# Placement of the normalisation scratch in the PEER block's overlaid SBUF

A Trainium2 kernel in raw Bass, reviewed for correctness before it was run.

## The reference

~~~python
import math
import jax, jax.numpy as jnp
from jax import lax
import numpy as np
D_MODEL = 1024
BATCH = 1
SEQ = 512
DEPTH = 2
N_MEM = 256
D_MIX = D_MODEL
D_RWKV = D_MIX // 2
RW_HEAD = 64
RW_HEADS = D_RWKV // RW_HEAD
RW_W_RANK = 64
RW_A_RANK = 64
RW_G_RANK = 128
RW_V_RANK = 32
RW_SPLITS = [D_RWKV, 2 * D_RWKV, 3 * D_RWKV, 3 * D_RWKV + RW_W_RANK, 3 * D_RWKV + RW_W_RANK + RW_A_RANK]
RW_COLS = 3 * D_RWKV + RW_W_RANK + RW_A_RANK + RW_G_RANK
D_S5 = D_MIX - D_RWKV
S5_CH = 16
S5_GROUPS = D_S5 // S5_CH
S5_STATE = 64
D_IN = RW_COLS + D_S5
XA_HEADS = 4
XA_HEAD = D_MODEL // XA_HEADS
PEER_HEADS = 8
PEER_NKEYS = 128
PEER_N = PEER_NKEYS * PEER_NKEYS
PEER_DQ = 256
PEER_DHALF = PEER_DQ // 2
PEER_TOPK = 16
PEER_BLOCK = 128
RMS_EPS = 1e-6
GN_EPS = 64e-5
kernel_name = 'hybrid_rwkv7_s5_peer_memxattn'
def rmsnorm(x, g):
    xf = x.astype(jnp.float32)
    y = xf * lax.rsqrt(jnp.mean(xf * xf, axis=-1, keepdims=True) + RMS_EPS)
    return (y * g.astype(jnp.float32)).astype(x.dtype)
def token_shift(z):
    return jnp.pad(z[:, :-1], ((0, 0), (1, 0), (0, 0)))
def rwkv7_recurrence(r, decay, k, v, a_vec, b_vec):
    bsz, _, nh, n = r.shape
    def step(state, inp):
        r_t, w_t, k_t, v_t, a_t, b_t = inp
        sa = jnp.einsum('bhij,bhj->bhi', state, a_t)
        state = (state * w_t[:, :, None, :] + sa[..., :, None] * b_t[..., None, :]
                 + v_t[..., :, None] * k_t[..., None, :])
        return state, jnp.einsum('bhij,bhj->bhi', state, r_t)
    xs = tuple(jnp.swapaxes(t, 0, 1) for t in (r, decay, k, v, a_vec, b_vec))
    s0 = jnp.zeros((bsz, nh, n, n), jnp.float32)
    _, y = lax.scan(step, s0, xs)
    return jnp.swapaxes(y, 0, 1)
def rwkv7_mix(z, h, mu, w0, w2, a0, a2, g2, k_k, k_a, r_k, lnx_g, lnx_b, v_first, vres):
    f32 = jnp.float32
    bsz, s, _ = z.shape
    z = z + (token_shift(z) - z) * mu
    r, k, v, wd, ad, gd = jnp.split(z, RW_SPLITS, axis=-1)
    w = -jax.nn.softplus(-(w0 + jnp.tanh(wd) @ w2)) - 0.5
    decay = jnp.exp(-jnp.exp(w.astype(f32)))
    if vres is None:
        v_first = v
    else:
        v0, v1, v2 = vres
        v = v + (v_first - v) * jax.nn.sigmoid(v0 + (h @ v1) @ v2)
    a = jax.nn.sigmoid(a0 + ad @ a2)
    g = jax.nn.sigmoid(gd) @ g2
    def heads(t):
        return t.reshape(bsz, s, RW_HEADS, RW_HEAD).astype(f32)
    kk = heads(k * k_k)
    kk = kk / jnp.maximum(jnp.sqrt(jnp.sum(kk * kk, axis=-1, keepdims=True)), 1e-12)
    k = k * (1.0 + (a - 1.0) * k_a)
    rh, kh, vh, ah = heads(r), heads(k), heads(v), heads(a)
    y = rwkv7_recurrence(rh, heads(decay), kh, vh, -kk, kk * ah)
    mean = jnp.mean(y, axis=-1, keepdims=True)
    var = jnp.mean(jnp.square(y - mean), axis=-1, keepdims=True)
    y = ((y - mean) * lax.rsqrt(var + GN_EPS)).reshape(bsz, s, D_RWKV)
    y = y * lnx_g.astype(f32) + lnx_b.astype(f32)
    bonus = jnp.sum(rh * kh * r_k.astype(f32), axis=-1, keepdims=True) * vh
    out = (y + bonus.reshape(bsz, s, D_RWKV)) * g.astype(f32)
    return out.astype(z.dtype), v_first
def complex_affine_combine(e1, e2):
    a1r, a1i, b1r, b1i = e1
    a2r, a2i, b2r, b2i = e2
    ar = a2r * a1r - a2i * a1i
    ai = a2r * a1i + a2i * a1r
    wr, wi = a2r[:, None], a2i[:, None]
    br = wr * b1r - wi * b1i + b2r
    bi = wr * b1i + wi * b1r + b2i
    return ar, ai, br, bi
def s5_mix(u, a_re, a_im, log_dt, b_re, b_im, c_re, c_im, d_skip, glu_w, glu_b, out_g):
    f32 = jnp.float32
    bsz, s, _ = u.shape
    uf = u.astype(f32).reshape(bsz, s, S5_GROUPS, S5_CH)
    lam_re = jnp.minimum(a_re.astype(f32), -1e-4)
    lam_im = a_im.astype(f32)
    dt = jnp.exp(log_dt.astype(f32))[:, None]
    mag = jnp.exp(lam_re * dt)
    lb_re = mag * jnp.cos(lam_im * dt)
    lb_im = mag * jnp.sin(lam_im * dt)
    den = lam_re * lam_re + lam_im * lam_im
    c1_re = ((lb_re - 1.0) * lam_re + lb_im * lam_im) / den
    c1_im = (lb_im * lam_re - (lb_re - 1.0) * lam_im) / den
    br, bi = b_re.astype(f32), b_im.astype(f32)
    bb_re = c1_re[..., None] * br - c1_im[..., None] * bi
    bb_im = c1_re[..., None] * bi + c1_im[..., None] * br
    bu_re = jnp.einsum('bsgc,gpc->sbgp', uf, bb_re)
    bu_im = jnp.einsum('bsgc,gpc->sbgp', uf, bb_im)
    ar_seq = jnp.broadcast_to(lb_re, (s, S5_GROUPS, S5_STATE))
    ai_seq = jnp.broadcast_to(lb_im, (s, S5_GROUPS, S5_STATE))
    _, _, x_re, x_im = lax.associative_scan(complex_affine_combine, (ar_seq, ai_seq, bu_re, bu_im), axis=0)
    y = (jnp.einsum('sbgp,gcp->bsgc', x_re, c_re.astype(f32))
         - jnp.einsum('sbgp,gcp->bsgc', x_im, c_im.astype(f32)))
    y = y.reshape(bsz, s, D_S5) + d_skip.astype(f32) * uf.reshape(bsz, s, D_S5)
    y = jax.nn.gelu(y)
    y = y * jax.nn.sigmoid(y @ glu_w.astype(f32) + glu_b.astype(f32))
    return rmsnorm(y, out_g).astype(u.dtype)
def mem_cross_attention(h, m, wq, wk, wv, wo):
    bsz, s, _ = h.shape
    q = (h @ wq).reshape(bsz, s, XA_HEADS, XA_HEAD)
    k = (m @ wk).reshape(bsz, N_MEM, XA_HEADS, XA_HEAD)
    v = (m @ wv).reshape(bsz, N_MEM, XA_HEADS, XA_HEAD)
    sc = jnp.einsum('bshd,bmhd->bhsm', q, k).astype(jnp.float32) * (XA_HEAD ** -0.5)
    p = jax.nn.softmax(sc, axis=-1).astype(v.dtype)
    o = jnp.einsum('bhsm,bmhd->bshd', p, v).reshape(bsz, s, D_MODEL)
    return o @ wo
def peer_ffn(h, wq, keys, u_tab, v_tab):
    bsz, s, d = h.shape
    hb = h.reshape(-1, PEER_BLOCK, d)
    def block(hc):
        q = (hc @ wq).reshape(PEER_BLOCK, PEER_HEADS, 2, PEER_DHALF)
        sc = jnp.einsum('thcd,hckd->thck', q, keys).astype(jnp.float32)
        s1, i1 = lax.top_k(sc[:, :, 0], PEER_TOPK)
        s2, i2 = lax.top_k(sc[:, :, 1], PEER_TOPK)
        cand = (s1[..., :, None] + s2[..., None, :]).reshape(PEER_BLOCK, PEER_HEADS, PEER_TOPK * PEER_TOPK)
        cidx = (i1[..., :, None] * PEER_NKEYS + i2[..., None, :]).reshape(PEER_BLOCK, PEER_HEADS, PEER_TOPK * PEER_TOPK)
        top, pos = lax.top_k(cand, PEER_TOPK)
        eidx = jnp.take_along_axis(cidx, pos, axis=-1)
        gate = jax.nn.softmax(top, axis=-1)
        ue = jnp.take(u_tab, eidx, axis=0)
        act = jax.nn.gelu(jnp.einsum('thkd,td->thk', ue, hc).astype(jnp.float32))
        ve = jnp.take(v_tab, eidx, axis=0)
        return jnp.einsum('thk,thkd->td', (gate * act).astype(ve.dtype), ve)
    return lax.map(block, hb).reshape(bsz, s, d)
def setup_inputs(seed: int = 0) -> dict:
    key = jax.random.key(seed)
    ks = iter(jax.random.split(key, 48))
    L = DEPTH
    LV = max(DEPTH - 1, 0)
    f32 = jnp.float32
    def nrm(shape, scale):
        return scale * jax.random.normal(next(ks), shape, f32)
    def gain(shape):
        return 1.0 + nrm(shape, 0.02)
    def unif(shape, lo, hi):
        return jax.random.uniform(next(ks), shape, f32, lo, hi)
    n_idx = jnp.arange(S5_STATE, dtype=f32)
    return {
        'x': nrm((BATCH, SEQ, D_MODEL), 1.0),
        'mem': nrm((BATCH, N_MEM, D_MODEL), 1.0),
        'norm_mix': gain((L, D_MODEL)),
        'w_in': nrm((L, D_MODEL, D_IN), D_MODEL ** -0.5),
        'rw_mu': unif((L, RW_COLS), 0.0, 1.0),
        'rw_w0': unif((L, D_RWKV), -6.0, -1.0),
        'rw_w2': nrm((L, RW_W_RANK, D_RWKV), 0.3 * RW_W_RANK ** -0.5),
        'rw_a0': nrm((L, D_RWKV), 0.3),
        'rw_a2': nrm((L, RW_A_RANK, D_RWKV), 0.3 * RW_A_RANK ** -0.5),
        'rw_g2': nrm((L, RW_G_RANK, D_RWKV), RW_G_RANK ** -0.5),
        'rw_kk': 0.85 + nrm((L, D_RWKV), 0.02),
        'rw_ka': gain((L, D_RWKV)),
        'rw_rk': nrm((L, RW_HEADS, RW_HEAD), 0.1),
        'rw_v0': 1.0 + nrm((LV, D_RWKV), 0.1),
        'rw_v1': nrm((LV, D_MODEL, RW_V_RANK), D_MODEL ** -0.5),
        'rw_v2': nrm((LV, RW_V_RANK, D_RWKV), 0.3 * RW_V_RANK ** -0.5),
        'rw_lnx_g': gain((L, D_RWKV)),
        'rw_lnx_b': nrm((L, D_RWKV), 0.01),
        's5_a_re': -0.5 + nrm((L, S5_GROUPS, S5_STATE), 0.01),
        's5_a_im': math.pi * n_idx + nrm((L, S5_GROUPS, S5_STATE), 0.01),
        's5_log_dt': unif((L, S5_GROUPS), math.log(1e-3), math.log(1e-1)),
        's5_b_re': nrm((L, S5_GROUPS, S5_STATE, S5_CH), (2 * S5_CH) ** -0.5),
        's5_b_im': nrm((L, S5_GROUPS, S5_STATE, S5_CH), (2 * S5_CH) ** -0.5),
        's5_c_re': nrm((L, S5_GROUPS, S5_CH, S5_STATE), S5_STATE ** -0.5),
        's5_c_im': nrm((L, S5_GROUPS, S5_CH, S5_STATE), S5_STATE ** -0.5),
        's5_d': nrm((L, D_S5), 1.0),
        's5_glu_w': nrm((L, D_S5, D_S5), D_S5 ** -0.5),
        's5_glu_b': nrm((L, D_S5), 0.01),
        's5_out_g': gain((L, D_S5)),
        'w_out': nrm((L, D_MIX, D_MODEL), D_MIX ** -0.5),
        'norm_xa': gain((L, D_MODEL)),
        'norm_mem': gain((L, D_MODEL)),
        'xa_wq': nrm((L, D_MODEL, D_MODEL), D_MODEL ** -0.5),
        'xa_wk': nrm((L, D_MODEL, D_MODEL), D_MODEL ** -0.5),
        'xa_wv': nrm((L, D_MODEL, D_MODEL), D_MODEL ** -0.5),
        'xa_wo': nrm((L, D_MODEL, D_MODEL), D_MODEL ** -0.5),
        'norm_ffn': gain((L, D_MODEL)),
        'peer_wq': nrm((L, D_MODEL, PEER_HEADS * PEER_DQ), D_MODEL ** -0.5),
        'peer_keys': nrm((L, PEER_HEADS, 2, PEER_NKEYS, PEER_DHALF), PEER_DHALF ** -0.5),
        'peer_u': nrm((L, PEER_N, D_MODEL), D_MODEL ** -0.5),
        'peer_v': nrm((L, PEER_N, D_MODEL), PEER_HEADS ** -0.5),
        'norm_final': gain((D_MODEL,)),
    }
def reference(x, mem, norm_mix, w_in, rw_mu, rw_w0, rw_w2, rw_a0, rw_a2, rw_g2, rw_kk, rw_ka, rw_rk,
              rw_v0, rw_v1, rw_v2, rw_lnx_g, rw_lnx_b, s5_a_re, s5_a_im, s5_log_dt, s5_b_re, s5_b_im,
              s5_c_re, s5_c_im, s5_d, s5_glu_w, s5_glu_b, s5_out_g, w_out, norm_xa, norm_mem,
              xa_wq, xa_wk, xa_wv, xa_wo, norm_ffn, peer_wq, peer_keys, peer_u, peer_v, norm_final):
    v_first = None
    for l in range(DEPTH):
        h = rmsnorm(x, norm_mix[l])
        z = h @ w_in[l]
        z_rw, u_s5 = z[..., :RW_COLS], z[..., RW_COLS:]
        vres = None if l == 0 else (rw_v0[l - 1], rw_v1[l - 1], rw_v2[l - 1])
        y_rw, v_first = rwkv7_mix(z_rw, h, rw_mu[l], rw_w0[l], rw_w2[l], rw_a0[l], rw_a2[l], rw_g2[l],
                                  rw_kk[l], rw_ka[l], rw_rk[l], rw_lnx_g[l], rw_lnx_b[l], v_first, vres)
        y_s5 = s5_mix(u_s5, s5_a_re[l], s5_a_im[l], s5_log_dt[l], s5_b_re[l], s5_b_im[l],
                      s5_c_re[l], s5_c_im[l], s5_d[l], s5_glu_w[l], s5_glu_b[l], s5_out_g[l])
        x = x + jnp.concatenate([y_rw, y_s5], axis=-1) @ w_out[l]
        x = x + mem_cross_attention(rmsnorm(x, norm_xa[l]), rmsnorm(mem, norm_mem[l]),
                                    xa_wq[l], xa_wk[l], xa_wv[l], xa_wo[l])
        x = x + peer_ffn(rmsnorm(x, norm_ffn[l]), peer_wq[l], peer_keys[l], peer_u[l], peer_v[l])
    return rmsnorm(x, norm_final)
_drawn_inputs = setup_inputs
def setup_inputs(seed=0):
    import zlib
    import numpy as np
    out = dict(_drawn_inputs(seed))
    spreads = {}
    factors = {'rw_w2': 3.166,
     'rw_kk': 3.061,
     'rw_v0': 17.189,
     'rw_lnx_g': 2.769,
     'rw_lnx_b': 3.934,
     's5_a_re': 63.824,
     's5_glu_b': 4.47,
     'norm_xa': 4.951,
     'norm_mem': 4.515,
     'norm_final': 8.409,
     'rw_v1': 5.934,
     'rw_v2': 5.876,
     'norm_ffn': 2.792}
    for name, (base, spread) in spreads.items():
        noise = np.random.default_rng([zlib.crc32(name.encode()), seed]).standard_normal(out[name].shape)
        drawn = base * np.exp(spread * noise) if base else spread * noise
        out[name] = __import__('jax').numpy.asarray(drawn.astype(out[name].dtype))
    for name, factor in factors.items():
        out[name] = (out[name] * factor).astype(out[name].dtype)
    return out
~~~

## The kernel before

This version failed with a data race:

~~~text
RaceCondition: Single-core race (core 0)
WRITE(peer_h_245) without proper synchronization with prior op WRITE(keys_220) that updates keys_loaded to 16, but this WRITE only waited on keys_loaded >= 0. The prior op is SDMA packets on HWDGE queue of SP (qSPDynamicHW) engines 0,1,2,3,4,5,6,7,8,9,10,11,12,13,14,15 (#74 on engine 0).
Prior Instruction I-5675 :  SP DMACopy out=[dt.float32@keys_220_set:[[2048, 128], [1, 2048]]] in=[dt.float32@in_peer_keys_set:[[2048, 128], [1, 2048]]] queue=qSPDynamicHW mode=Copy oob_is_err=True cce_op=AluOpType.bypass single_packet=False ant_dge_precooked=True  update:S[keys_loaded]+=16
Current Instruction I-16475 : DVE TensorScalarPtr wait:S[vec_step]>=340 out=[dt.float32@peer_h_245_set:[[4096, 128], [1, 512]]] in=[dt.float32@xT_set:[[4096, 128], [1, 512]], dt.float32@vec_set+24:[[98, 128], [1, 1]], dt.float32@peer_rstd_248_set:[[512, 128], [1, 512]]] op0=AluOpType.mult reverse0=False op1=AluOpType.mult reverse1=False apply_transpose=False is_tensor_scalar_addr=False is_scalar_tensor_tensor=True is_tensor_tensor_scan=False negate_second_output=False  update:S[h_scaled]++1
~~~

Parts that the change does not touch are left out, as marked.

~~~python
import math
from contextlib import ExitStack
import concourse.bass as bass
from concourse import mybir
F32 = mybir.dt.float32
BF16 = mybir.dt.bfloat16
F32R = mybir.dt.float32r
ALU = mybir.AluOpType
ACT = mybir.ActivationFunctionType
AX = mybir.AxisListType
P = 128
D = 1024
KD = D // P
T = 512
DEPTH = 2
N_MEM = 256
D_HALF = 512
KH = D_HALF // P
RW_TILES = 14
IN_TILES = 18
HEADS, HEAD = 8, 64
CH = 64
NCH = T // CH
TB = T // P
S5_PAIRS = 16
S5_C = 16
SC = 8
SN = T // SC
XA_HEADS, XA_HEAD = 4, 256
PH, NKEY, TOPK = 8, 128, 16
HALF_KEYS = NKEY // 2
RMS_EPS, GN_EPS = 1e-6, 64e-5
DECAY_SCALE = -math.exp(-0.5)
TWO_PI_HI, TWO_PI_LO = 6.28125, 2 * math.pi - 6.28125
PI_IN = 3.1415925
ROUND = 12582912.0
LOWEST = -3.0e38
VEC = {}
# ... lines 39 to 44 left out
NVEC = _at
FREEING = [f"{n}{b}" for b in range(2) for n in (
# ... lines 47 to 54 left out
class Program:
# ... lines 56 to 59 left out
    def counts(self, name):
        if name not in self.known:
            self.known[name] = Signal(self.ctx.enter_context(self.nc.semaphore(name)))
            self.known[name].base = int(name in FREEING)
        return self.known[name]
    def sbuf(self, name, shape, dt):
        self.made += 1
        return self.nc.sbuf_tensor(f"{name}_{self.made}", shape, dt)
    def psum(self, name, shape, dt):
        self.made += 1
        return self.nc.psum_tensor(f"{name}_{self.made}", shape, dt)
# ... lines 71 to 124 left out
def norm(pg, src, gain, dst, n):
    nc = pg.nc
    squared, summed, meaned, rooted = (pg.counts(s) for s in ("norm_squared", "norm_summed", "norm_meaned", "norm_rooted"))
    vec_step = pg.counts("vec_step")
    with ExitStack() as ctx:
        sq = ctx.enter_context(pg.sbuf("norm_sq", [P, KD, n], F32))
        root = ctx.enter_context(pg.sbuf("norm_root", [P, n], F32))
        rstd = ctx.enter_context(pg.sbuf("norm_rstd", [P, n], F32))
        ps = ctx.enter_context(pg.psum("norm_ps", [P, n], F32))
        block = ctx.enter_context(nc.Block())
        @block.scalar
        def _(act):
            for k in range(KD):
                act.activation(sq[:, k, :], src[:, k, :], ACT.Square).then_inc(squared.sem, 1)
            act.wait_ge(meaned.sem, meaned.at(1))
            act.activation(root[:, :], rstd[:, :], ACT.Sqrt).then_inc(rooted.sem, 1)
        @block.tensor
        def _(pe):
            for k in range(KD):
                pe.wait_ge(squared.sem, squared.at(k + 1))
                last = pe.matmul(ps[:, :], pg.c["ones"][:, :], sq[:, k, :], start=(k == 0), stop=(k == KD - 1))
            last.then_inc(summed.sem, 1)
        @block.vector
        def _(dve):
            link = linker(dve, vec_step)
            dve.wait_ge(summed.sem, summed.at(1))
            dve.tensor_scalar(rstd[:, :], ps[:, :], 1.0 / D, RMS_EPS, ALU.mult, ALU.add).then_inc(meaned.sem, 1)
            dve.wait_ge(rooted.sem, rooted.at(1))
            link(dve.reciprocal(rstd[:, :], root[:, :]))
            for k in range(KD):
                last = dve.scalar_tensor_tensor(out=dst[:, k, :], in0=src[:, k, :], scalar=gain[:, k:k + 1],
                                                in1=rstd[:, :], op0=ALU.mult, op1=ALU.mult)
            link(last)
    squared.passed(KD)
# ... lines 159 to 169 left out
def project(pg, weights, tiles, kt, rhs, n, dest, add=False, parts=None):
# ... lines 171 to 177 left out
    turns = tiles // 2
    with ExitStack() as ctx:
        def buf(name, shape, dt=F32R):
            return ctx.enter_context(pg.sbuf(name, shape, dt))
# ... lines 182 to 271 left out
def mixer(pg, layer):
    nc, dram = pg.nc, pg.dram
    def buf(own, name, shape):
        return own.enter_context(pg.sbuf(name, shape, F32))
    with ExitStack() as whole:
        mixT = buf(whole, "mixT", [P, KD, T])
        with ExitStack() as rw:
            v, rk, wag = buf(rw, "v", [P, KH, T]), buf(rw, "rk", [P, 2, KH, T]), buf(rw, "wag", [P, 2, T])
            h = buf(rw, "h", [P, KD, T])
            norm(pg, pg.xT, vec(pg, "norm_mix"), h, T)
            with ExitStack() as own:
                zb = buf(own, "zb", [P, IN_TILES, T + 1])
                project(pg, dram["w_in"][layer], IN_TILES, KD, h, T, zb[:, :, 1:T + 1])
# ... lines 285 to 299 left out
def token_shift(pg, layer, zb, rk, v, wag, mixT):
# ... lines 301 to 303 left out
    mu = vec(pg, "mu")
    with ExitStack() as ctx:
        diff = [ctx.enter_context(pg.sbuf(f"shift_diff{b}", [P, T], F32)) for b in range(2)]
        block = ctx.enter_context(nc.Block())
# ... lines 308 to 327 left out
def rwkv_prepare(pg, layer, rk, wag, h, r, mixT):
# ... lines 329 to 338 left out
    kinds = (["v"] if layer else []) + ["w", "a", "g"]
    with ExitStack() as ctx:
        def buf(name, shape):
            return ctx.enter_context(pg.sbuf(name, shape, F32))
# ... lines 343 to 471 left out
LEVELS = 5
TOK, GRAM, LOW = 1, 2, 3
INNER = lambda level: 2 + 2 * level
OUTER = lambda level: 3 + 2 * level
AKV, XZ, RQ, Y, FH = 14, 15, 16, 17, 18
BATCHES = 18
V_GRAM, V_LOW = 1, 2
V_INNER = lambda level: 1 + 2 * level
V_OUTER = lambda level: 2 + 2 * level
V_RQ, V_F = 13, 14
V_BATCHES = 14
A_TOK, A_AKV, A_XZ, A_Y, A_H = 1, 2, 3, 4, 5
A_BATCHES = 5
def rwkv_chunks(pg, r, st):
# ... lines 486 to 488 left out
    cleared, vec_step = pg.counts("chunk_cleared"), pg.counts("vec_step")
    with ExitStack() as ctx:
        def buf(name, shape):
            return [ctx.enter_context(pg.sbuf(f"{name}{g}", shape, F32)) for g in range(2)]
# ... lines 493 to 675 left out
def rwkv_states(pg, st):
    nc = pg.nc
    moved, stepped = pg.counts("state_multiplied"), pg.counts("state_stepped")
    y_summed, y_taken = pg.counts("y_summed"), pg.counts("y_taken")
    with ExitStack() as ctx:
        ps = [ctx.enter_context(pg.psum(f"state_ps{b}", [P, KH, P], F32)) for b in range(2)]
        yps = [ctx.enter_context(pg.psum(f"state_yps{t}", [P, T], F32)) for t in range(KH)]
# ... lines 683 to 711 left out
def rwkv_finish(pg, r, st, mixT):
# ... lines 713 to 715 left out
    vec_step = pg.counts("vec_step")
    with ExitStack() as ctx:
        ps = [ctx.enter_context(pg.psum(f"gn_ps{b}", [P, T], F32)) for b in range(8)]
        block = ctx.enter_context(nc.Block())
# ... lines 720 to 760 left out
def s5(pg, layer, mixT):
    nc = pg.nc
    with ExitStack() as whole:
        def buf(own, name, shape):
            return own.enter_context(pg.sbuf(name, shape, F32))
        yT = mixT[:, KH:KD, :]
        own = whole.enter_context(ExitStack())
        s = {n: buf(own, n, sh) for n, sh in (
            ("e_in", [P, 2, SC, 4, P]),
# ... lines 770 to 777 left out
def s5_tables(pg, layer, s):
# ... lines 779 to 784 left out
    taps_cleared = pg.counts("s5_taps_cleared")
    with ExitStack() as ctx:
        def buf(name, shape):
            return ctx.enter_context(pg.sbuf(name, shape, F32))
# ... lines 789 to 970 left out
def s5_run(pg, layer, s, mixT, yT):
# ... lines 972 to 976 left out
    cleared, vec_step = pg.counts("s5_state_cleared"), pg.counts("vec_step")
    with ExitStack() as ctx:
        def buf(name, shape):
            return ctx.enter_context(pg.sbuf(name, shape, F32))
        rot, sc, x = buf("s5_rot_in", [P, 2, S5_PAIRS, SN]), buf("s5_scan", [P, 2, S5_PAIRS, SN]), buf("s5_x", [P, 2, S5_PAIRS, SN + 1])
        tmp = buf("s5_tmp", [P, 2, S5_PAIRS, SN])
        with ExitStack() as one:
            sps = [one.enter_context(pg.psum(f"s5s_ps{b}", [P, 4, 2, SN], F32)) for b in range(4)]
            yps = [one.enter_context(pg.psum(f"s5y_ps{b}", [P, SN, SC], F32)) for b in range(4)]
# ... lines 986 to 1053 left out
def s5_gate(pg, yT, glu, mixT):
    nc = pg.nc
    gated, multiplied, squared, summed = (pg.counts(n) for n in ("glu_gated", "glu_multiplied", "glu_squared", "glu_summed"))
    meaned, rooted, vec_step = pg.counts("glu_meaned"), pg.counts("glu_rooted"), pg.counts("vec_step")
    with ExitStack() as ctx:
        rstd = ctx.enter_context(pg.sbuf("glu_rstd", [P, T], F32))
        ps = ctx.enter_context(pg.psum("glu_ps", [P, T], F32))
        block = ctx.enter_context(nc.Block())
        @block.scalar
        def _(act):
# ... lines 1064 to 1069 left out
            act.wait_ge(meaned.sem, meaned.at(1))
            act.activation(rstd[:, :], rstd[:, :], ACT.Sqrt).then_inc(rooted.sem, 1)
        @block.tensor
        def _(pe):
# ... lines 1074 to 1078 left out
        def _(dve):
# ... lines 1080 to 1083 left out
            dve.wait_ge(summed.sem, summed.at(1))
            dve.tensor_scalar(rstd[:, :], ps[:, :], 1.0 / D_HALF, RMS_EPS, ALU.mult, ALU.add).then_inc(meaned.sem, 1)
            dve.wait_ge(rooted.sem, rooted.at(1))
            link(dve.reciprocal(rstd[:, :], rstd[:, :]))
            for t in range(KH):
                last = dve.scalar_tensor_tensor(out=mixT[:, KH + t, :], in0=yT[:, t, :],
                                                scalar=vec(pg, "out_g")[:, t:t + 1], in1=rstd[:, :],
                                                op0=ALU.mult, op1=ALU.mult)
            link(last)
    for a, k in ((gated, KH), (multiplied, KH), (squared, KH), (summed, 1), (meaned, 1), (rooted, 1)):
        a.passed(k)
def cross_attention(pg, layer):
    nc, dram = pg.nc, pg.dram
    loaded = pg.counts("mem_loaded")
    def buf(own, name, shape):
        return own.enter_context(pg.sbuf(name, shape, F32))
    with ExitStack() as whole:
        v = buf(whole, "xa_v", [P, 2, D])
        kT, qT, h = buf(whole, "xa_k", [P, KD, N_MEM]), buf(whole, "xa_q", [P, KD, T]), buf(whole, "xa_h", [P, KD, T])
        with ExitStack() as own:
            mem, mh = buf(own, "mem", [P, KD, N_MEM]), buf(own, "mem_h", [P, KD, N_MEM])
            with nc.Block() as block:
# ... lines 1106 to 1114 left out
        project(pg, dram["xa_wq"][layer], KD, KD, h, T, qT)
        attend(pg, qT, kT, v, h)
        project(pg, dram["xa_wo"][layer], KD, KD, h, T, pg.xT, add=True)
def memory_values(pg, layer, mh, v):
    nc = pg.nc
    loaded, summed, taken = pg.counts("wv_loaded"), pg.counts("v_summed"), pg.counts("v_taken")
    with ExitStack() as ctx:
        w = ctx.enter_context(pg.sbuf("xa_wv", [P, KD, D], F32))
        ps = [ctx.enter_context(pg.psum(f"v_ps{b}", [P, T], F32)) for b in range(4)]
        block = ctx.enter_context(nc.Block())
        @block.sync
        def _(sp):
            sp.dma_start(w[:, :, :], pg.dram["xa_wv"][layer]).then_inc(loaded.sem, 16)
        @block.tensor
        def _(pe):
            pe.wait_ge(loaded.sem, loaded.at(16))
            for m in range(2):
                for half in range(2):
                    for k in range(KD):
                        last = pe.matmul(ps[2 * m + half][:, :], mh[:, k, m * P:(m + 1) * P],
                                         w[:, k, half * T:(half + 1) * T], start=(k == 0), stop=(k == KD - 1))
                    last.then_inc(summed.sem, 1)
        @block.scalar
        def _(act):
            for m in range(2):
                for half in range(2):
                    act.wait_ge(summed.sem, summed.at(2 * m + half + 1))
                    act.activation(v[:, m, half * T:(half + 1) * T], ps[2 * m + half][:, :], ACT.Copy) \
                        .then_inc(taken.sem, 1)
    loaded.passed(16)
    summed.passed(4)
    taken.passed(4)
def attend(pg, qT, kT, v, oT):
    nc = pg.nc
    scale = XA_HEAD ** -0.5
    scored, maxed, exped = pg.counts("xa_scored"), pg.counts("xa_maxed"), pg.counts("xa_exped")
    normed, flipped, flip_taken = pg.counts("xa_normed"), pg.counts("xa_flipped"), pg.counts("xa_flip_taken")
    mixed, mix_taken, vec_step = pg.counts("xa_mixed"), pg.counts("xa_mix_taken"), pg.counts("vec_step")
    units = [(hd, tb) for hd in range(XA_HEADS) for tb in range(TB)]
    n = len(units)
    with ExitStack() as ctx:
        def buf(name, shape):
            return ctx.enter_context(pg.sbuf(name, shape, F32))
        prob, probT = buf("xa_prob", [P, 2, N_MEM]), buf("xa_probT", [P, 2, 2, T])
        stats = buf("xa_stats", [P, 3, n])
        sps = [ctx.enter_context(pg.psum(f"xas_ps{b}", [P, N_MEM], F32)) for b in range(2)]
        fps = [ctx.enter_context(pg.psum(f"xaf_ps{b}", [P, 2, P], F32)) for b in range(2)]
        ops = [ctx.enter_context(pg.psum(f"xao_ps{b}", [P, T], F32)) for b in range(2)]
        block = ctx.enter_context(nc.Block())
        @block.tensor
        def _(pe):
            def scores(i):
                hd, tb = units[i]
                if i >= 2:
                    pe.wait_ge(exped.sem, exped.at(i - 1))
                for j in range(2):
                    last = pe.matmul(sps[i % 2][:, :], qT[:, 2 * hd + j, tb * P:(tb + 1) * P], kT[:, 2 * hd + j, :],
                                     start=(j == 0), stop=(j == 1))
                last.then_inc(scored.sem, 1)
            scores(0)
            for i, (hd, tb) in enumerate(units):
                if i + 1 < n:
                    scores(i + 1)
                pe.wait_ge(normed.sem, normed.at(i + 1))
                if i >= 2:
                    pe.wait_ge(flip_taken.sem, flip_taken.at(i - 1))
                for m in range(2):
                    last = pe.transpose(fps[i % 2][:, m, :], prob[:, i % 2, m * P:(m + 1) * P], pg.c["ident"][:, :])
                last.then_inc(flipped.sem, 1)
                if tb == TB - 1:
                    pe.wait_ge(flip_taken.sem, flip_taken.at(i + 1))
                    for j in range(2):
                        o = 2 * hd + j
                        if o >= 2:
                            pe.wait_ge(mix_taken.sem, mix_taken.at(o - 1))
                        for m in range(2):
                            last = pe.matmul(ops[j][:, :], v[:, m, o * P:(o + 1) * P], probT[:, hd % 2, m, :],
                                             start=(m == 0), stop=(m == 1))
                        last.then_inc(mixed.sem, 1)
        @block.vector
        def _(dve):
            link = linker(dve, vec_step)
            def maximum(i):
                dve.wait_ge(scored.sem, scored.at(i + 1))
                link(dve.reduce_max(stats[:, 0, i:i + 1], sps[i % 2][:, :], AX.X))
                dve.tensor_scalar(stats[:, 0, i:i + 1], stats[:, 0, i:i + 1], -scale, None, ALU.mult).then_inc(maxed.sem, 1)
            maximum(0)
            for i, (hd, tb) in enumerate(units):
                if i + 1 < n:
                    maximum(i + 1)
                dve.wait_ge(exped.sem, exped.at(i + 1))
                link(dve.reciprocal(stats[:, 2, i:i + 1], stats[:, 1, i:i + 1]))
                dve.tensor_scalar(prob[:, i % 2, :], prob[:, i % 2, :], stats[:, 2, i:i + 1], None, ALU.mult) \
                    .then_inc(normed.sem, 1)
                if tb == TB - 1:
                    for j in range(2):
                        o = 2 * hd + j
                        dve.wait_ge(mixed.sem, mixed.at(o + 1))
                        dve.tensor_copy(oT[:, o, :], ops[j][:, :]).then_inc(mix_taken.sem, 1)
        @block.scalar
        def _(act):
            def exponential(i):
                act.wait_ge(maxed.sem, maxed.at(i + 1))
                if i >= 2:
                    act.wait_ge(flipped.sem, flipped.at(i - 1))
                act.activation(prob[:, i % 2, :], sps[i % 2][:, :], ACT.Exp, bias=stats[:, 0, i:i + 1], scale=scale,
                               accum_out=stats[:, 1, i:i + 1]).then_inc(exped.sem, 1)
            exponential(0)
            for i, (hd, tb) in enumerate(units):
                if i + 1 < n:
                    exponential(i + 1)
                act.wait_ge(flipped.sem, flipped.at(i + 1))
                if tb == 0 and hd >= 2:
                    act.wait_ge(mixed.sem, mixed.at(2 * (hd - 1)))
                act.activation(probT[:, hd % 2, :, tb * P:(tb + 1) * P], fps[i % 2][:, :, :], ACT.Copy) \
                    .then_inc(flip_taken.sem, 1)
    for s in (scored, maxed, exped, normed, flipped, flip_taken):
        s.passed(n)
    mixed.passed(KD)
    mix_taken.passed(KD)
NRAW, NSPLIT, NPS = 3, 3, 2
UPS_HEAD, UPS_BRIDGE = 8, 6
GROUP = 16
GROUPS = T // GROUP
SPILL = 32
SLAB = 16
SLABS = NKEY // SLAB
GBANKS = 6
QTILES = 2 * PH
UPS_GROUP = lambda g: 1 + g % 2
def stream_order():
    order = [("q", 0), ("q", 1)]
    up = 0
    for hd in range(PH):
        if hd + 1 < PH:
            order += [("q", 2 * hd + 2), ("q", 2 * hd + 3)]
        order += [("u", up + j) for j in range(UPS_HEAD)]
        up += UPS_HEAD
    order += [("u", e) for e in range(up, NKEY)]
    return order
STREAM = stream_order()
UPS = len(STREAM)
BRIDGE = 2 + (PH - 1) * (UPS_HEAD + 2) + UPS_HEAD
GROUP_AT = [BRIDGE + UPS_BRIDGE + sum(UPS_GROUP(i) for i in range(g)) for g in range(GROUPS + 1)]
def peer(pg, layer):
    nc = pg.nc
    U32 = mybir.dt.uint32
    loaded = [pg.counts(f"tile_loaded{b}") for b in range(NRAW)]
    high_made, low_made = pg.counts("tile_high_made"), pg.counts("tile_low_made")
    summed, taken = pg.counts("tile_summed"), pg.counts("tile_taken")
    act_stored, act_loaded = ([pg.counts(f"act_{n}{b}") for b in range(2)] for n in ("stored", "loaded"))
    gates_stored, slab_loaded = ([pg.counts(f"gates_{n}{b}") for b in range(2)] for n in ("stored", "loaded"))
    keys_loaded = pg.counts("keys_loaded")
    scored, score_taken, searched = pg.counts("key_scored"), pg.counts("key_score_taken"), pg.counts("key_searched")
    shifted, exped, found = pg.counts("top_shifted"), pg.counts("top_exped"), pg.counts("route_found")
    flipped, flip_taken = pg.counts("route_flipped"), pg.counts("route_flip_taken")
    onehots_made, spread, gates_taken = pg.counts("onehots_made"), pg.counts("gates_spread"), pg.counts("gates_taken")
    weighed, added = pg.counts("up_weighed"), pg.counts("down_added")
    vec_step = pg.counts("vec_step")
    squared, meaned, rooted, squares_summed = (pg.counts(f"norm_{n}") for n in ("squared", "meaned", "rooted", "summed"))
    h_scaled, h_high_made, h_low_made = pg.counts("h_scaled"), pg.counts("h_high_made"), pg.counts("h_low_made")
    queries, tables = pg.dram["peer_wq"][layer], (pg.dram["peer_u"][layer], pg.dram["peer_v"][layer])
    acts, gates = pg.dram["acts"], pg.dram["gates"]
    with ExitStack() as ctx:
        def buf(name, shape, dt=F32, own=ctx):
            return own.enter_context(pg.sbuf(name, shape, dt))
        h_high, h_low = (buf(n, [P, KD, T], F32R) for n in ("peer_h_high", "peer_h_low"))
        raw = [buf(f"tile{b}", [P, D]) for b in range(NRAW)]
        wh, wl = ([buf(f"tile_{n}{b}", [P, D], F32R) for b in range(NSPLIT)] for n in ("high", "low"))
        up = [buf(f"up_act{b}", [P, T]) for b in range(2)]
        route = buf("route", [P, 3, T])
        acts_in, mixed = ([buf(f"{n}{b}", [P, T]) for b in range(2)] for n in ("act_in", "weighed"))
        gh, gl = ([buf(f"gate_{n}{b}", [P, T], F32R) for b in range(NSPLIT)] for n in ("high", "low"))
        with ExitStack() as own:
            keys = buf("keys", [P, 2 * PH, NKEY], own=own)
            q = buf("queries", [P, 2, 2, T], own=own)
            sc = buf("key_scores", [P, 2, TB, 2, NKEY], own=own)
            rest = buf("key_rest", [P, 4, 2 * NKEY], own=own)
            top, at = buf("key_top", [P, TB, 2, TOPK], own=own), buf("key_at", [P, TB, 2, TOPK], U32, own=own)
            atf, cand = buf("key_atf", [P, TB, 2, TOPK], own=own), buf("cand", [P, TB, TOPK, TOPK], own=own)
            best, pos = buf("best", [P, TB, PH * TOPK], own=own), buf("pos", [P, TB, TOPK], U32, own=own)
            spot = [buf(f"spot{j}", [P, TB, TOPK], U32, own=own) for j in range(2)]
            spotf = [buf(f"spotf{j}", [P, TB, TOPK], own=own) for j in range(2)]
            hit = [buf(f"hit{j}", [P, TB, TOPK, TOPK], own=own) for j in range(2)]
            chosen, total = buf("chosen", [P, TB, 3, PH * TOPK], own=own), buf("total", [P, TB * PH, 1], own=own)
        with ExitStack() as own:
            one = [buf(f"onehot{b}", [P, GROUP, NKEY], own=own) for b in range(2)]
            same = buf("same", [P, GROUP, NKEY], own=own)
            two = [buf(f"onehot_gates{b}", [P, GROUP, NKEY], own=own) for b in range(2)]
            spill = [buf(f"gates_out{b}", [P, NKEY, SPILL], own=own) for b in range(2)]
        with ExitStack() as own:
            h, sq = buf("peer_h", [P, KD, T], own=own), buf("peer_sq", [P, KD, T], own=own)
            root, rstd = buf("peer_root", [P, T], own=own), buf("peer_rstd", [P, T], own=own)
        gain = vec(pg, "norm_ffn")
        slabs = [buf(f"gates_in{b}", [P, T // SPILL, SLAB * SPILL]) for b in range(2)]
        ps = [ctx.enter_context(pg.psum(f"peer_ps{b}", [P, T], F32)) for b in range(KD)]
        sps = [[ps[2 + 2 * b + x][:, :].rearrange("p (t x n) -> p t x n", t=2, x=2) for x in range(2)] for b in range(2)]
        block = ctx.enter_context(nc.Block())
        @block.sync
        def _(sp):
            def load(m):
                if m >= NRAW:
                    sp.wait_ge(low_made.sem, low_made.at(m - NRAW + 1))
                kind, i = STREAM[m] if m < UPS else ("v", m - UPS)
                source = queries[i] if kind == "q" else tables[int(kind == "v")][i]
                sp.dma_start(raw[m % NRAW][:, :], source).then_inc(loaded[m % NRAW].sem, 16)
            def store(m):
                kind, e = STREAM[m]
                if kind == "u":
                    sp.wait_ge(taken.sem, taken.at(m + 1))
                    sp.dma_start(acts[e], up[e % 2][:, :]).then_inc(act_stored[e % 2].sem, 16)
            def store_gates(n):
                sp.wait_ge(gates_taken.sem, gates_taken.at(8 * (n + 1)))
                sp.dma_start(gates[n], spill[n % 2][:, :, :]).then_inc(gates_stored[n % 2].sem, 16)
            def load_slab(s):
                if s >= 2:
                    sp.wait_ge(weighed.sem, weighed.at(SLAB * (s - 1)))
                else:
                    for b in range(2):
                        sp.wait_ge(gates_stored[b].sem, gates_stored[b].at(16 * (T // SPILL // 2)))
                sp.dma_start(slabs[s % 2][:, :, :], gates[:, :, s * SLAB:(s + 1) * SLAB, :].rearrange("g p k t -> p g (k t)")) \
                    .then_inc(slab_loaded[s % 2].sem, 16)
            def load_act(e):
                if e >= 2:
                    sp.wait_ge(weighed.sem, weighed.at(e - 1))
                sp.wait_ge(act_stored[e % 2].sem, act_stored[e % 2].at(16 * (e // 2 + 1)))
                sp.dma_start(acts_in[e % 2][:, :], acts[e]).then_inc(act_loaded[e % 2].sem, 16)
            late = 6
            gates_at = {GROUP_AT[2 * n + 2] + late: n for n in range(T // SPILL)}
            for m in range(UPS + NRAW):
                load(m)
                if m == 1:
                    sp.dma_start(keys[:, :, :], pg.dram["peer_keys"][layer]).then_inc(keys_loaded.sem, 16)
                if late <= m < UPS:
                    store(m - late)
                if m in gates_at:
                    store_gates(gates_at[m])
                    if gates_at[m] == T // SPILL - 1:
                        load_slab(0)
                        load_act(0)
                        load_act(1)
            for m in range(UPS - late, UPS):
                store(m)
            load_slab(1)
            for e in range(2, NKEY):
                if e + 1 >= NRAW and e + 1 < NKEY:
                    load(UPS + e + 1)
                load_act(e)
                if e % SLAB == 4 and 2 <= e // SLAB + 1 < SLABS:
                    load_slab(e // SLAB + 1)
        @block.tensor
        def _(pe):
            def tile(m):
                pe.wait_ge(low_made.sem, low_made.at(m + 1))
                if m >= NPS:
                    pe.wait_ge(taken.sem, taken.at(m - NPS + 1))
                for k in range(KD):
                    if m == 0:
                        pe.wait_ge(h_low_made.sem, h_low_made.at(k + 1))
                    w = slice(k * P, (k + 1) * P)
                    last = product(pe, ps[m % NPS][:, :], (wh[m % NSPLIT][:, w], wl[m % NSPLIT][:, w]),
                                   (h_high[:, k, :], h_low[:, k, :]), k == 0, k == KD - 1)
                last.then_inc(summed.sem, 1)
            def score(hd):
                if hd == 0:
                    pe.wait_ge(keys_loaded.sem, keys_loaded.at(16))
                pe.wait_ge(taken.sem, taken.at(STREAM.index(("q", 2 * hd + 1)) + 1))
                if hd >= 2:
                    pe.wait_ge(score_taken.sem, score_taken.at(2 * (hd - 1)))
                for tb in range(TB):
                    for x in range(2):
                        last = pe.matmul(sps[hd % 2][tb // 2][:, tb % 2, x, :], q[:, hd % 2, x, tb * P:(tb + 1) * P],
                                         keys[:, 2 * hd + x, :], start=True, stop=True)
                last.then_inc(scored.sem, 1)
            def spread_gates(g):
                pe.wait_ge(onehots_made.sem, onehots_made.at(g + 1))
                for c in range(GROUP // 4):
                    n = g * (GROUP // 4) + c
                    if n >= GBANKS:
                        pe.wait_ge(gates_taken.sem, gates_taken.at(n - GBANKS + 1))
                    for t in range(4):
                        last = pe.matmul(ps[2 + n % GBANKS][:, t * NKEY:(t + 1) * NKEY], one[g % 2][:, 4 * c + t, :],
                                         two[g % 2][:, 4 * c + t, :], start=True, stop=True)
                    last.then_inc(spread.sem, 1)
            for k in range(KD):
                pe.wait_ge(squared.sem, squared.at(k + 1))
                last = pe.matmul(ps[KD - 1][:, :], pg.c["ones"][:, :], sq[:, k, :], start=(k == 0), stop=(k == KD - 1))
            last.then_inc(squares_summed.sem, 1)
            tile(0)
            tile(1)
            m = 2
            for hd in range(PH):
                if hd == 0:
                    score(0)
                n = UPS_HEAD + 2 * (hd + 1 < PH)
                for i in range(n):
                    tile(m + i)
                    if i == 3 and hd + 1 < PH:
                        score(hd + 1)
                m += n
            for i in range(UPS_BRIDGE):
                tile(BRIDGE + i)
                if i == 2:
                    pe.wait_ge(found.sem, found.at(1))
                    for tb in range(TB):
                        bank = ps[2 + tb][:, :].rearrange("p (j n) -> p j n", n=P)
                        for j in range(3):
                            last = pe.transpose(bank[:, j, :], chosen[:, tb, j, :], pg.c["ident"][:, :])
                        last.then_inc(flipped.sem, 1)
            for g in range(GROUPS):
                for m in range(GROUP_AT[g], GROUP_AT[g + 1]):
                    tile(m)
                spread_gates(g)
            for m in range(GROUP_AT[GROUPS], UPS):
                tile(m)
            for e in range(NKEY):
                m = UPS + e
                pe.wait_ge(low_made.sem, low_made.at(m + 1))
                if e == 0:
                    pe.wait_ge(gates_taken.sem, gates_taken.at(T // 4))
                for k in (2, 3, 4, 5, 6, 7, 0, 1):
                    if e == 0 and k == 0:
                        pe.wait_ge(taken.sem, taken.at(UPS))
                    w = slice(k * P, (k + 1) * P)
                    last = product(pe, ps[k][:, :], (wh[m % NSPLIT][:, w], wl[m % NSPLIT][:, w]),
                                   (gh[m % NSPLIT][:, :], gl[m % NSPLIT][:, :]), e == 0, e == NKEY - 1)
                last.then_inc(summed.sem, 1)
        @block.scalar
        def _(act):
            def high(m):
                act.wait_ge(loaded[m % NRAW].sem, loaded[m % NRAW].at(16 * (m // NRAW + 1)))
                if m >= NSPLIT:
                    act.wait_ge(summed.sem, summed.at(m - NSPLIT + 1))
                if m >= UPS:
                    act.wait_ge(weighed.sem, weighed.at(m - UPS + 1))
                    split_high(act, gh[m % NSPLIT][:, :], mixed[m % 2][:, :])
                split_high(act, wh[m % NSPLIT][:, :], raw[m % NRAW][:, :]).then_inc(high_made.sem, 1)
            def take(m):
                kind, i = STREAM[m]
                act.wait_ge(summed.sem, summed.at(m + 1))
                if kind == "q":
                    hd, x = i // 2, i % 2
                    if hd >= 2:
                        act.wait_ge(scored.sem, scored.at(hd - 1))
                    act.activation(q[:, hd % 2, x, :], ps[m % NPS][:, :], ACT.Copy).then_inc(taken.sem, 1)
                else:
                    if i >= 2:
                        act.wait_ge(act_stored[i % 2].sem, act_stored[i % 2].at(16 * (i // 2)))
                    act.activation(up[i % 2][:, :], ps[m % NPS][:, :], ACT.Gelu_apprx_tanh).then_inc(taken.sem, 1)
            def step(m):
                take(m)
                if m + NSPLIT < UPS:
                    high(m + NSPLIT)
            def take_scores(hd):
                act.wait_ge(scored.sem, scored.at(hd + 1))
                if hd >= 2:
                    act.wait_ge(searched.sem, searched.at(hd - 1))
                for x in range(2):
                    act.activation(sc[:, hd % 2, 2 * x:2 * x + 2, :, :], sps[hd % 2][x], ACT.Copy).then_inc(score_taken.sem, 1)
            def take_gates(g):
                for c in range(GROUP // 4):
                    n = g * (GROUP // 4) + c
                    act.wait_ge(spread.sem, spread.at(n + 1))
                    tg = n // 8
                    if n % 8 == 0 and tg >= 2:
                        act.wait_ge(gates_stored[tg % 2].sem, gates_stored[tg % 2].at(16 * (tg // 2)))
                    act.activation(spill[tg % 2][:, :, 4 * (n % 8):4 * (n % 8) + 4],
                                   ps[2 + n % GBANKS][:, :].rearrange("p (t k) -> p k t", k=NKEY), ACT.Copy) \
                        .then_inc(gates_taken.sem, 1)
            for k in range(KD):
                act.activation(sq[:, k, :], pg.xT[:, k, :], ACT.Square).then_inc(squared.sem, 1)
            for m in range(2):
                high(m)
            act.wait_ge(meaned.sem, meaned.at(1))
            act.activation(root[:, :], rstd[:, :], ACT.Sqrt).then_inc(rooted.sem, 1)
            high(2)
            for k in range(KD):
# ... lines 1492 to 1524 left out
        def _(dve):
# ... lines 1526 to 1598 left out
            dve.wait_ge(squares_summed.sem, squares_summed.at(1))
            dve.tensor_scalar(rstd[:, :], ps[KD - 1][:, :], 1.0 / D, RMS_EPS, ALU.mult, ALU.add).then_inc(meaned.sem, 1)
            lows(1)
            dve.wait_ge(rooted.sem, rooted.at(1))
            link(dve.reciprocal(rstd[:, :], root[:, :]))
            def h_left(k):
                dve.wait_ge(h_high_made.sem, h_high_made.at(k + 1))
                split_low(dve, h_low[:, k, :], h[:, k, :], h_high[:, k, :]).then_inc(h_low_made.sem, 1)
            for k in range(KD):
                dve.scalar_tensor_tensor(out=h[:, k, :], in0=pg.xT[:, k, :], scalar=gain[:, k:k + 1], in1=rstd[:, :],
                                         op0=ALU.mult, op1=ALU.mult).then_inc(h_scaled.sem, 1)
                if k >= 2:
# ... lines 1611 to 1674 left out
def build(nc, dram, out):
    with ExitStack() as ctx:
        def keep(name, shape, dt=F32):
            return ctx.enter_context(nc.sbuf_tensor(name, shape, dt))
# ... lines 1679 to 1687 left out
        for layer in range(DEPTH):
# ... lines 1689 to 1691 left out
            peer(pg, layer)
        with ExitStack() as own:
            yT = own.enter_context(pg.sbuf("yT", [P, KD, T], F32))
            norm(pg, pg.xT, vec(pg, "norm_final"), yT, T)
# ... lines 1696 to 1701 left out
def kernel(**inputs):
# ... lines 1703 to 1706 left out
    L = DEPTH
# ... lines 1708 to 1745 left out
    for name, v in arrays.items():
        v = np.ascontiguousarray(v)
        sent[f"in_{name}"] = v
        dram[name] = nc.dram_tensor(f"in_{name}", v.shape, mybir.dt.from_np(v.dtype), kind="ExternalInput").ap()
    out = nc.dram_tensor("out", (P, KD, T), F32, kind="ExternalOutput").ap()
    dram["acts"] = nc.dram_tensor("acts", (NKEY, P, T), F32, kind="Internal").ap()
    dram["gates"] = nc.dram_tensor("gates", (T // SPILL, P, NKEY, SPILL), F32, kind="Internal").ap()
# ... lines 1753 to 1757 left out
~~~

## The change

The PEER block computes its own RMS norm, overlapped with the first weight loads, and needs short-lived scratch for the scaled input, its squares, the root and the reciprocal root. The change allocates that scratch just above `keys` and releases it before the routing buffers are allocated. The key table can then arrive by DMA at the start of the block while the norm runs, and the query, score and search buffers reuse the norm's bytes once it is finished. Instructions and semaphores stay as they were.

~~~diff
--- before.py
+++ after.py
@@ -1286,8 +1286,11 @@
         acts_in, mixed = ([buf(f"{n}{b}", [P, T]) for b in range(2)] for n in ("act_in", "weighed"))
         gh, gl = ([buf(f"gate_{n}{b}", [P, T], F32R) for b in range(NSPLIT)] for n in ("high", "low"))
         with ExitStack() as own:
             keys = buf("keys", [P, 2 * PH, NKEY], own=own)
+            with ExitStack() as start:
+                h, sq = buf("peer_h", [P, KD, T], own=start), buf("peer_sq", [P, KD, T], own=start)
+                root, rstd = buf("peer_root", [P, T], own=start), buf("peer_rstd", [P, T], own=start)
             q = buf("queries", [P, 2, 2, T], own=own)
             sc = buf("key_scores", [P, 2, TB, 2, NKEY], own=own)
             rest = buf("key_rest", [P, 4, 2 * NKEY], own=own)
             top, at = buf("key_top", [P, TB, 2, TOPK], own=own), buf("key_at", [P, TB, 2, TOPK], U32, own=own)
@@ -1301,11 +1304,8 @@
             one = [buf(f"onehot{b}", [P, GROUP, NKEY], own=own) for b in range(2)]
             same = buf("same", [P, GROUP, NKEY], own=own)
             two = [buf(f"onehot_gates{b}", [P, GROUP, NKEY], own=own) for b in range(2)]
             spill = [buf(f"gates_out{b}", [P, NKEY, SPILL], own=own) for b in range(2)]
-        with ExitStack() as own:
-            h, sq = buf("peer_h", [P, KD, T], own=own), buf("peer_sq", [P, KD, T], own=own)
-            root, rstd = buf("peer_root", [P, T], own=own), buf("peer_rstd", [P, T], own=own)
         gain = vec(pg, "norm_ffn")
         slabs = [buf(f"gates_in{b}", [P, T // SPILL, SLAB * SPILL]) for b in range(2)]
         ps = [ctx.enter_context(pg.psum(f"peer_ps{b}", [P, T], F32)) for b in range(KD)]
         sps = [[ps[2 + 2 * b + x][:, :].rearrange("p (t x n) -> p t x n", t=2, x=2) for x in range(2)] for b in range(2)]
~~~

## The check

The check is the build for the chip, then a run in the instruction-level simulator with its race detector on. The run must end, and the outputs must be finite and agree with the reference within bounds. The ways it can end:

A. it passes
B. a data race: two accesses to the same memory (SBUF, PSUM or DRAM) that nothing orders, a PSUM bank conflict among them
C. a semaphore race: a wait that different increments can meet, or an increment or clear that is not ordered with a wait and can change what the wait sees
D. deadlock or hang: instructions wait on each other for ever, whether the build finds the cycle, the simulator stops, or the run times out
E. NaN or inf turns up in an output or on the way
F. wrong values: finite, but they differ from the reference by more than the check allows
G. a read of memory that was never written or still holds another tile's data, or an access out of bounds
H. the build refuses the kernel: no space, an operand or instruction that the hardware rules do not allow, or a check of the builder such as low-precision accumulation
I. the chip stops the program with an error

## The review, before the run

Layout first, in fp32 words per partition from the overlay base, assuming stack allocation. That assumption fits the old failure, where `peer_h` landed on `keys`.

- `keys` takes 2048 words, [0, 2048).
- The scratch follows: `h` [2048, 6144), `sq` [6144, 10240), `root` [10240, 10752), `rstd` [10752, 11264).
- `start` then closes and the routing buffers reuse the range. `q` is [2048, 4096) and `sc` is [4096, 6144). `rest`, `top`, `at`, `atf`, `cand`, `best`, `pos`, `spot` and `spotf` run up to 9408. `hit` is [9408, 11456), `chosen` starts at 11456, and `total` ends at 13024.

The reported race is removed. Nothing in the norm touches [0, 2048), so the unguarded `keys` DMA after `load(1)` meets no writer there.

New overlaps:

- **`q` over `h[0..3]`.** ACT's first `q` write, `take(0)`, waits for `summed.at(1)`. PE increments that after `tile(0)`, which waits `h_low_made.at(k + 1)` for all eight k. Each `h_left(k)` on DVE reads `h` and first waits `h_high_made.at(k + 1)`. So both readers of `h` have finished. `tile` reads only `h_high` and `h_low`, which lie outside the overlay.
- **`sc` over `h[4..7]`.** `take_scores(0)` waits for `scored`, which comes after `taken` for two query tiles. That is later still. Safe.
- **`rest` to `hit[0]` over `sq`.** ACT writes `sq` and PE reads it under `squared`. The last of the eight matmuls increments `squares_summed`, and DVE waits for that before anything else in the norm. The search also depends on scores. Safe.
- **`hit` over `root` and `rstd`.** ACT reads `rstd` and writes `root`, then increments `rooted`, which DVE awaits. DVE's own eight reads of `rstd` increment `h_scaled`. ACT awaits it and answers with `h_high_made`, and DVE waits for eight of those. Even a strict same-engine rule is met.

Older overlays:

- `one` [0, 4096) covers `keys` and `q`. DVE writes it after the search, behind `keys_loaded`, `scored` and `score_taken`.
- `spill` [10240, 18432) covers `root`, `rstd` and `chosen`. ACT writes it only after `spread`, which follows `onehots_made`. PE's transposes of `chosen` precede that in PE order.
- `slabs` [0, 16384) are loaded only after every `gates_stored`.

PSUM: `ps[KD - 1]` holds the norm sum. Its next writer is `spread_gates` at n = 5, behind `onehots_made`, long after DVE read it. Scores use banks 2 to 5 and streamed tiles use banks 0 and 1. The Trainium skill's PSUM page makes a bank touched by two engines at once an error, and these waits rule that out.

Deadlock: ACT runs eight squares, `high(0)`, `high(1)`, waits `meaned`, takes the square root, runs `high(2)`, then the h splits. `high(2)` needs only `loaded`, because 2 < NSPLIT. PE finishes the norm sum before `tile(0)`. No cycle shows, and the change adds no wait.

Space: the routing overlay peaks at 13024 words, below the 18432 of the one-hot overlay, so the block's peak is unchanged. About 43520 words, 170 KiB, are in use before `xT` and constants, within the usable SBUF the skill's SBUF page gives.

Values: the same operations on the same operands. Nothing in the scratch is read before it is written.

Least trusted: the omitted lines. The old run stopped in layer 0 inside the norm, so the rest of this merged block has no evidence from it. The tail of the h loop must call `h_left` for all eight k. The closing `passed` calls must advance `squared`, `squares_summed`, `meaned` and `rooted`, which share names with `norm()`, plus `h_scaled`, `h_high_made` and `h_low_made`. A missed one would make layer 1 waits pass early.

A 0.72, B 0.10, C 0.04, D 0.04, E 0.01, F 0.06, G 0.01, H 0.01, I 0.01

Forecast: A

## The result

The version deadlocked.

~~~text
DeadlockException: Deadlock detected!
simulate(): machine quiescent with 42 timeline(s) still parked — deadlock:
  core 0 I-11379: parked on DeviceAcquire { device: Engine { engine: PE, component: WAIT_STAGE }, role: OTHER, parts: DeviceParts { mask: 65535, mode: 0 } }
  core 0 I-11379: parked on SemWait { wait: SyncWait { sync_type: semaphore, id: 198, ant_name: Some("tile_taken"), wait_mode: sem_ge_imm, wait_value: Some(141), wait_reg: None }, receive_overhead_ns: 29 }
  core 0 I-11380: parked on DeviceAcquire { device: Engine { engine: PE, component: WAIT_STAGE }, role: OTHER, parts: DeviceParts { mask: 65535, mode: 0 } }
  core 0 I-11381: parked on DeviceAcquire { device: Engine { engine: PE, component: WAIT_STAGE }, role: OTHER, parts: DeviceParts { mask: 65535, mode: 0 } }
  core 0 I-11382: parked on DeviceAcquire { device: Engine { engine: PE, component: WAIT_STAGE }, role: OTHER, parts: DeviceParts { mask: 65535, mode: 0 } }
  core 0 I-11383: parked on DeviceAcquire { device: Engine { engine: PE, component: WAIT_STAGE }, role: OTHER, parts: DeviceParts { mask: 65535, mode: 0 } }
  core 0 I-11384: parked on DeviceAcquire { device: Engine { engine: PE, component: WAIT_STAGE }, role: OTHER, parts: DeviceParts { mask: 65535, mode: 0 } }
  core 0 I-11385: parked on DeviceAcquire { device: Engine { engine: PE, component: WAIT_STAGE }, role: OTHER, parts: DeviceParts { mask: 65535, mode: 0 } }
  core 0 I-11386: parked on DeviceAcquire { device: Engine { engine: PE, component: WAIT_STAGE }, role: OTHER, parts: DeviceParts { mask: 65535, mode: 0 } }
  core 0 I-1
~~~

## The repair

A later version passed the same check. Against the failing version:

~~~diff
--- before.py
+++ after.py
@@ -1339,27 +1339,27 @@
                     sp.wait_ge(weighed.sem, weighed.at(e - 1))
                 sp.wait_ge(act_stored[e % 2].sem, act_stored[e % 2].at(16 * (e // 2 + 1)))
                 sp.dma_start(acts_in[e % 2][:, :], acts[e]).then_inc(act_loaded[e % 2].sem, 16)
             late = 6
             gates_at = {GROUP_AT[2 * n + 2] + late: n for n in range(T // SPILL)}
             for m in range(UPS + NRAW):
                 load(m)
                 if m == 1:
                     sp.dma_start(keys[:, :, :], pg.dram["peer_keys"][layer]).then_inc(keys_loaded.sem, 16)
-                if late <= m < UPS:
+                if m >= late:
                     store(m - late)
                 if m in gates_at:
                     store_gates(gates_at[m])
                     if gates_at[m] == T // SPILL - 1:
                         load_slab(0)
                         load_act(0)
                         load_act(1)
-            for m in range(UPS - late, UPS):
+            for m in range(UPS + NRAW - late, UPS):
                 store(m)
             load_slab(1)
             for e in range(2, NKEY):
                 if e + 1 >= NRAW and e + 1 < NKEY:
                     load(UPS + e + 1)
                 load_act(e)
                 if e % SLAB == 4 and 2 <= e // SLAB + 1 < SLABS:
                     load_slab(e // SLAB + 1)
         @block.tensor
~~~

## Which parts matter

Each of these was run through the same check:

- only the part of the repair at lines 1348 to 1348 (from `if late <= m < UPS:`) of the failing version: failed with a data race ("RaceCondition: Single-core race (core 0) / WRITE(acts) without proper synchronization with prior op WRITE(acts) that updates act_stored1 to 992, but this WRITE only waited on act_stored1 >= 976. Both are SDMA packets (numbered per (queue, engine) ring, over the whole run, in the order their producers registered them): prior is packets on HWDGE queue of SP (qSPDynamicHW) engines 0,1,2,3,4,5,6,7,8,9,10,11,12,13,14,15 (#361 on engine 0); current is packets on HWDGE queue of SP (qSPDynamicHW) engines 0,1,2,3,4,5,6,7,8,9,10,11,12,13,14,15 (#365 on engine 0): ")
- only the part of the repair at lines 1356 to 1356 (from `for m in range(UPS - late, UPS):`) of the failing version: deadlocked, as before

## Why

**Numbers.** `STREAM` holds 16 query tiles and 128 up tiles, so `UPS` is 144. It ends with consecutive up tiles. Position 143 is expert 127, position 140 is expert 124 and position 138 is expert 122.

**The printed wait.** PE is parked on `tile_taken` at 141. In `tile(m)` that wait is `taken.at(m - NPS + 1)`, so m = 142 with a zero base, as in layer 0. `tile(142)` waits on `low_made.at(143)` first, so that wait has passed. What is missing is `take(140)` on ACT.

**The SP order.** `for m in range(UPS + NRAW)` runs m = 0 to 146 and calls `load(m)` each time. `if late <= m < UPS:` stops the stores at m = 143, which issues `store(137)`. Trips 144, 145 and 146 only load. Their waits are `low_made` at 142, 143 and 144. `store(138)` comes after all three, in `for m in range(UPS - late, UPS)`.

**The ACT order.** `step(m)` calls `take(m)` and then `high(m + NSPLIT)`. So `take(140)` precedes `high(143)`.

**The cycle.**
- `take(140)` writes `up[0]` for expert 124. It waits for `act_stored[0]` at 16 * 62 = 992, which is the even experts through 122. The last of these is `store(138)`.
- `store(138)` stands behind `load(146)` on SP.
- `load(146)` waits for `low_made.at(144)`, the low part of tile 143, which follows `high(143)`.
- `high(143)` stands behind `take(140)` on ACT.

PE's `tile(142)` is a bystander queued on `take(140)`.

The two trips before it do pass. `load(144)` needs `take(138)`, which needs `store(136)`. `load(145)` needs `take(139)`, which needs `store(137)`. Both stores are issued inside the loop. Along this run of up tiles `load(m)` needs `store(m - 8)`. The loop supplies that two trips earlier, until the stores stop while the loads go on.

**What the reviewed change did.** Moving the norm's scratch added no wait and touched none of these lines. They were already in the earlier version, which stopped in the norm before reaching them.

**The repair.** `if m >= late:` issues stores 138, 139 and 140 on trips 144, 145 and 146, so `store(138)` is ahead of `load(146)`. This removes the cycle itself. The tail then becomes `range(UPS + NRAW - late, UPS)`, positions 141 to 143, so that nothing is stored twice.

The partial runs agree. The tail change alone still deadlocks, because the loop still stops its stores early. The loop change alone gets past the deadlock and races on `acts`, because the old tail stores 138 to 140 again.

The race's numbers fit `store(139)`, expert 123. Its first issue raises `act_stored1` to 16 * 62 = 992. SP's progress through `load(146)` implies no take after `take(140)`. `take(139)` and `take(140)` waited for 976 on parity 1 and 992 on parity 0, so the repeat of `store(138)` is ordered and the repeat of `store(139)` is not. Both lines are therefore needed.

**Not settled.** The tool text is cut off before any SP or ACT entry. The ACT loop that calls `step` and the DVE low splits are left out above. The cycle is read from the printed helpers and fits every printed number.

## On a chip

Yes. The cycle lies in the program order of the SP and ACT instruction streams and in their semaphore waits, so by the code a chip would stall at the same point whatever the timing. The Trainium skill's page on debugging hangs lists unsatisfiable semaphore waits among the causes of a kernel hang; no chip run is shown.

## The review in hindsight

The step that went wrong is the deadlock paragraph, which ends "No cycle shows, and the change adds no wait." It traced only the start: squares, `high(0)` to `high(2)`, the square root, the h splits, the norm sum and `tile(0)`. It did not follow the 144-tile stream to its end.

The printed code was enough to test that, taking `step` to be called in tile order. `if late <= m < UPS:` stops the stores at m = 143, while `range(UPS + NRAW)` keeps loading to 146. Setting `load(146)` against `take(140)`'s `act_stored` wait of 992 closes the loop through `step`'s order of `take` before `high`.

The review rightly said that the old run stopped inside the norm, so nothing after it was proven. It then placed its distrust in "the omitted lines", although the fault was in printed ones. That the change adds no wait says nothing about waits never yet reached.

The overlay analysis has held: the reported race did not recur, and the repair leaves the scratch placement as reviewed.

## What to carry to other kernels

When a change removes an early failure, treat all later code as untested, and trace loops to their last trips as well as their first. Where one engine's in-order instruction stream issues both loads and lagged stores, write down which store each load depends on through the other engines, and check that it is issued earlier in that stream, especially where the stores stop before the loads. When work moves from a drain loop into the main loop, shrink the drain by the same trips: here the half-made edit issues three stores twice, and it raced on `acts`.
